# A change to a kernel

A Trainium2 kernel in raw Bass. Each change is traced through the code before it is run; then its result is given, and at the end why.

## The inputs

From the reference program:

~~~python
D_MODEL = 1024
BATCH = 1
SEQ = 256
DEPTH = 1
DEC_BATCH = 8
DEC_SEQ = 4
PAST_LEN = 2048
PAGE_SIZE = 128
MIX_DIM = D_MODEL
RWKV_DIM = MIX_DIM // 2
HEAD_DIM = 64
RWKV_HEADS = RWKV_DIM // HEAD_DIM
CONV_DIM = MIX_DIM - RWKV_DIM
CONV_WIDTH = 31
DECAY_LORA = 64
AAA_LORA = 64
GATE_LORA = 128
VRES_LORA = 32
SHIFT_DIM = 3 * RWKV_DIM + DECAY_LORA + AAA_LORA + GATE_LORA
PROJ_DIM = SHIFT_DIM + 2 * CONV_DIM
N_EXPERTS = 32
TOP_K = 4
D_FF = D_MODEL
SWIGLU_LIMIT = 7.0
SWIGLU_ALPHA = 1.702
EXPERT_BLOCK = 128
LN_EPS = 1e-5
GN_EPS = 64e-5
DEEPNORM_ALPHA = (2 * DEPTH) ** 0.25
DEEPNORM_BETA = (8 * DEPTH) ** -0.25
kernel_name = "rwkv7_conformer_conv_moe_deepnorm_adaln_step"
~~~

The reference program's inputs, by name, type and shape:

~~~text
x_prompt: float32 [1, 256, 1024]
x_sample: float32 [8, 4, 1024]
state_wkv: float32 [1, 8, 8, 64, 64]
state_shift: float32 [1, 8, 1792]
state_conv: float32 [1, 8, 30, 512]
c_prompt: float32 [1, 1024]
c_sample: float32 [8, 1024]
w_in: float32 [1, 1024, 2816]
tm_mu: float32 [1, 1792]
w0: float32 [1, 512]
w2: float32 [1, 64, 512]
a0: float32 [1, 512]
a2: float32 [1, 64, 512]
g2: float32 [1, 128, 512]
v0: float32 [0, 512]
v1: float32 [0, 512, 32]
v2: float32 [0, 32, 512]
k_k: float32 [1, 512]
k_a: float32 [1, 512]
r_k: float32 [1, 8, 64]
lnx_g: float32 [1, 512]
lnx_b: float32 [1, 512]
conv_w: float32 [1, 31, 512]
conv_b: float32 [1, 512]
conv_ln_g: float32 [1, 512]
conv_ln_b: float32 [1, 512]
w_out: float32 [1, 1024, 1024]
ada_w: float32 [1, 1024, 6144]
ada_b: float32 [1, 6144]
ln1_g: float32 [1, 1024]
ln1_b: float32 [1, 1024]
ln2_g: float32 [1, 1024]
ln2_b: float32 [1, 1024]
router_w: float32 [1, 1024, 32]
router_b: float32 [1, 32]
w_gu: float32 [1, 32, 1024, 2048]
b_gu: float32 [1, 32, 2048]
w_dn: float32 [1, 32, 1024, 1024]
b_dn: float32 [1, 32, 1024]
~~~

## The kernel

This version passes the check below. Parts that the changes do not touch are left out, as marked.

~~~python
from contextlib import ExitStack
import concourse.bass as bass
from concourse import mybir
F32 = mybir.dt.float32
I32 = mybir.dt.int32
U32 = mybir.dt.uint32
ALU = mybir.AluOpType
ACT = mybir.ActivationFunctionType
AX = mybir.AxisListType.X
P = 128
D = 1024
KD = D // P
NPR = 256
NB, NT = 8, 4
NS = NB * NT
N = NPR + NS
TILES = [(0, P), (P, P), (NPR, NS)]
H, HD = 8, 64
CH = 4
SH = 14
ZB = 22
EXT = 1 + NPR + NB * (1 + NT)
TAPS = 31
PC = TAPS - 1 + NPR
SC = TAPS - 1 + NT
UW = PC + NB * SC
L = 32
E = 32
FF = D
C = 64
MAXIT = E + (N * 4) // (C + 1)
END_BANKS = [0, 3, 4, 5, 6, 7]
VECTOR_SUM = (0, 1)
ALPHA = 2.0 ** 0.25
C0 = 0.6065306597126334
SHIFT_ORDER = [4, 5, 6, 7, 12, 13, 0, 1, 2, 3, 8, 9, 10, 11]
Z_K, Z_LORA, Z_R = CH, CH + 2, 2 * CH + 2
POOL_CH = 2
WB = 6
NORM_STEPS = [("stats", 0), ("stats", 1), ("factors", 0), ("stats", 2), ("factors", 1), ("out", 0), ("factors", 2),
              ("out", 1), ("out", 2)]
LN_EPS, GN_EPS = 1e-5, 64e-5
LIMIT, SWI = 7.0, 1.702
def columns(*widths):
    at, table = 0, {}
    for name, width in widths:
        table[name] = at
        at += width
    return table, at
PAR, NPAR = columns(("mu", SH), ("w0", CH), ("a0", CH), ("kk", CH), ("ka", CH), ("rk", CH), ("lg", CH), ("lb", CH),
                    ("cw", CH * TAPS), ("cb", CH), ("cg", CH), ("cbt", CH), ("adab", 2 * KD))
CST, NCST = columns(("ident", P), ("tri", 2 * P), ("low", P), ("tri_s", 2 * NS), ("low_s", NS), ("scan", N),
                    ("head", P), ("c512", P), ("sel", P + NS), ("before", P), ("ones", P),
                    ("slot", C), ("bmask", NB), ("item", MAXIT + 1))
def rounds(t):
    return 4 if t < 2 else 1
SLOTS = 10
FIRST = 4
PER_LOOP = 5
PEELED = E % PER_LOOP
FILLS = 6 * PER_LOOP // SLOTS
def place(j, c):
    p = FIRST + 6 * j + c
    return p % SLOTS, p // SLOTS + (p % SLOTS >= FIRST)
def psum_units():
# ... lines 66 to 75 left out
            if m < rounds(t):
                names += [f"NT{t}_{m}_{g}" for g in range(2)]
            names += [f"TT{t}_{m}_{g}" for g in range(2)]
        names += [f"W{t}", f"ZA{t}", f"ZV{t}"]
        if t < 2:
            for q in range(4):
                names += [f"U{t}_{q}_0", f"U{t}_{q}_1", f"Y{t}_{q}_0", f"Y{t}_{q}_1", f"S{t}_{q}"]
        else:
            names += ["cv", "UY0", "UY1", "Us"] + [f"Ss{b}" for b in range(CH)]
        names += [f"Y{t}"]
    names += [f"gm{b}" for b in range(CH)] + [f"gv{b}" for b in range(CH)]
    names += [f"{x}_{t}_{j}" for x in ("g1", "mix") for t in range(3) for j in range(2) if (x, t) != ("g1", 1)]
    for t in range(3):
        names += [f"{x}_{t}_{j}" for x in ("sc2", "sh2") for j in range(2)] if t != 1 else []
        names += [f"hT{t}_{j}" for j in range(2)] + [f"lg{t}"]
    names += ["rank0", "rank1", "rank2", "count", "gt0", "gt1", "gt2"]
    table = {n: (i % 7, i // 7) for i, n in enumerate(names)}
    table.update(row0=(7, 0), row1=(7, 1))
    return table
class Counted:
    def __init__(self, eng, step):
        self.eng, self.step, self.n = eng, step, {}
    def __call__(self, ins, sem=None, wait=True):
        sem = self.step if sem is None else sem
        self.n[sem.name] = self.n.get(sem.name, 0) + 1
        ins.then_inc(sem, 1)
        if wait:
            self.eng.wait_ge(sem, self.n[sem.name])
def build(nc, io):
    unit = psum_units()
    with ExitStack() as ctx:
        def sem(name):
            return ctx.enter_context(nc.semaphore(name))
        arena = ctx.enter_context(nc.sbuf_tensor("arena", [P, 53000], F32))
        cumi = ctx.enter_context(nc.sbuf_tensor("cumi", [P, E + 1], I32))
        item_i = ctx.enter_context(nc.sbuf_tensor("item_i", [P, MAXIT + 1], I32))
        top_i = ctx.enter_context(nc.sbuf_tensor("top_i", [P, 3, 8], U32))
        slot_i = ctx.enter_context(nc.sbuf_tensor("slot_i", [P, 12], U32))
        ps = ctx.enter_context(nc.psum_tensor("ps", [P, 8, 512], F32))
        y_dram = nc.dram_tensor("y_slots", (MAXIT * C, D), F32, kind="Internal").ap()
        res_dram = nc.dram_tensor("residual", (3, P, D), F32, kind="Internal").ap()
        gate2_dram = nc.dram_tensor("gate2_rows", (9, 2, 512), F32, kind="Internal").ap()
        def at(off, *shape):
            n = 1
            for s in shape:
                n *= s
            a = arena[:, off:off + n]
            if len(shape) == 2:
                a = a.rearrange("p (a b) -> p a b", a=shape[0])
            if len(shape) == 3:
                a = a.rearrange("p (a b c) -> p a b c", a=shape[0], b=shape[1])
            return a
        W = CH * N
# ... lines 129 to 132 left out
        o += NPAR
        cst = at(o, NCST)
        o += NCST
        h2 = at(o, 3, D)
        o += 3 * D
        gslot = at(o, 3, E)
        o += 3 * E
        gates = at(o, 3, 4)
        o += 12
        gT = at(o, N)
        o += N
        small = at(o, 400)
        o += 400
        moe0 = o
# ... lines 147 to 149 left out
        o += 4 * P
        pick = at(o, 3, C)
        o += 3 * C
        sel_e = at(o, C)
        o += C
        gateS, sigS, linS, actS, yS = [at(o + 512 * i, 512) for i in range(5)]
        actT = at(o + 2560, 4, P)
        gS = at(40960 + NPAR + CST["tri"], 512)
        item_m, item_f = at(o, MAXIT + 1, E), at(o + 2048, MAXIT + 1)
        assert o + 3072 <= 53000
# ... lines 160 to 168 left out
        AR = at(25216, CH, 2, N)
# ... lines 170 to 186 left out
        ada_buf = [at(32768 + i * 4096, KD, 512) for i in range(2)]
        ada_first = ada_buf + [at(16640 + i * 4096, KD, 512) for i in range(2)]
        win_buf = [at(25216 + i * 1024, KD, P) for i in range(WB)]
        w_out = at(32768, KD, D)
        lora = at(moe0 + 512, 2, 512)
        shift_in = at(moe0, SH, NB)
        shift_out = at(moe0 + 6144, SH, 9)
        cvr = at(MK0 + 3072, N)
        omk = small[:, 0:CH]
        xin, lnp, xa, tA = at(0, 3, D), at(3072, 2, D), at(5120, 3, D), at(moe0 + 2304, 2, D)
        oh, mk, lgt, Gd, ohs = at(11264, 12, E), at(11648, 3, E), at(11744, 3, E), at(11840, 3, E), at(moe0 + 2 * FF, 12, E)
        rw, rb, h2T = at(12288, KD, E), at(12544, E), at(moe0, KD, N)
        stats = small[:, 320:356].rearrange("p (t a b) -> p t a b", t=3, a=2)
        mv, rstd, nmr = small[:, 356:362].rearrange("p (t a) -> p t a", t=3), small[:, 362:365], small[:, 365:368]
        top_v, idxf, esum = small[:, 20:28], small[:, 28:36], small[:, 40:41]
        e4 = small[:, 236:248].rearrange("p (t k) -> p t k", t=3)
        cnt, npf, npt, cumf = small[:, 48:80], small[:, 80:112], small[:, 112:144], small[:, 144:177]
        sidx, slotv = small[:, 180:192], small[:, 192:288]
        yg, fr = at(0, 12, D), at(36352, 3, D)
        fx, fg, fln, bdn = at(24576, 3, D), at(27648, 2, D), at(30720, 2, D), at(32768, D)
        dgate = at(34816, 12, P)
        def c_(name, w, n=P, p0=0):
            return cst[p0:p0 + n, CST[name]:CST[name] + w]
        def p_(name, i):
            return par[:, PAR[name] + i:PAR[name] + i + 1]
        ident = c_("ident", P)
        def smp(a):
            return a.rearrange("p (b t) -> p b t", b=NB)
        filled = [sem(f"bank{b}_filled") for b in range(8)]
        emptied = [sem(f"bank{b}_emptied") for b in range(8)]
        (conv_rest_done, cond_in, sum_ready, norm_ready, normed, dgate_ready, prod_done, router_in, zero_ready, ring_free, var_ready, root_ready, params_in, x_in, rows_in, ada_used, states_in, lora_in, wkv_in, wout_in, tail_in, moe_in, csig_ready, cs_ready,
         h_ready, zm_ready, tanh_ready, gsig_ready, u_ready, sq_ready, rk_ready, cum_ready, exp_ready, tilde_ready,
         st_ready, tt0_ready, zr_ready, um_ready, conv_done, ysq_ready, yc_ready, cvc_ready, cvsq_ready, cvn_ready,
         cvsg_ready, cat_ready, x1_ready, h2_ready, delta_ready, e4_ready, mask_ready, gd_ready, shift_ready,
         table_ready, stored, spilled, vstep, astep) = [sem(n) for n in (
             "conv_rest_done cond_in sum_ready norm_ready normed dgate_ready conv_products router_in zero_ready ring_free var_ready root_ready params_in x_in rows_in ada_used states_in lora_in wkv_in wout_in tail_in moe_in csig_ready cs_ready "
             "h_ready zm_ready tanh_ready gsig_ready u_ready sq_ready rk_ready cum_ready exp_ready tilde_ready "
             "st_ready tt0_ready zr_ready um_ready conv_done ysq_ready yc_ready cvc_ready cvsq_ready cvn_ready "
             "cvsg_ready cat_ready x1_ready h2_ready delta_ready e4_ready mask_ready gd_ready shift_ready "
             "table_ready stored spilled vector_step scalar_step").split()]
        first_in = [sem(f"ada_first_in{i}") for i in range(4)]
        ada_in = [sem(f"ada_in{i}") for i in range(2)]
        win_in = [sem(f"win_in{i}") for i in range(WB)]
        chunk_in = [sem(f"place{i}_in") for i in range(SLOTS)]
        (slot_ready, pick_ready, sel_ready, gathered, rows_read, tokens_turned, hTe_ready, gu_done, gate_ready, lin_ready, sig_ready, prod_ready, act_ready,
         act_turned, actT_ready, dn_done, y_out, y_stored, final_in, bias_ready, out_ready, fstep) = [
             sem(n) for n in ("slot_ready pick_ready sel_ready gathered rows_read tokens_turned hTe_ready gu_done gate_ready lin_ready sig_ready "
                              "prod_ready act_ready act_turned actT_ready dn_done y_out y_stored final_in bias_ready "
                              "out_ready final_step").split()]
        rowsg_in = [sem(f"rows_gathered{t}") for t in range(3)]
        def evicted(eng, name):
            b, i = unit[name]
            eng.wait_ge(emptied[b], i + 1)
        def arrived(eng, name):
            b, i = unit[name]
            eng.wait_ge(filled[b], i + 1)
            return ps[:, b, :]
        def read(ins, name):
            ins.then_inc(emptied[unit[name][0]], 1)
            return name
        block = ctx.enter_context(nc.Block())
        @block.sync
        def _(sp):
            sp.dma_start(cT, io["cT"]).then_inc(cond_in, 16)
            def load_ada(n):
                if n < 6:
                    arrived(sp, "first")
                elif n == 9:
                    arrived(sp, "row0")
                else:
                    sp.wait_ge(ada_used, n - 5 - (n > 9))
                sp.dma_start(ada_buf[n % 2], io["ada"][n]).then_inc(ada_in[n % 2], 16)
            for n in range(4):
                sp.dma_start(ada_first[n], io["ada"][n]).then_inc(first_in[n], 16)
                if n == 1:
                    sp.dma_start(cst, io["cst"]).then_inc(params_in, 16)
                    sp.dma_start(par, io["par"]).then_inc(params_in, 16)
            sp.dma_start(hT, io["xT"]).then_inc(x_in, 16)
# ... lines 265 to 282 left out
            for j in range(2):
                sp.dma_start(y_dram[E * C:MAXIT * C, 512 * j:512 * j + 512].rearrange("(p a) n -> p a n", p=64),
                             zero[0:64, :].unsqueeze(1).to_broadcast([64, MAXIT - E, 512])).then_inc(y_stored, 16)
            sp.wait_ge(shift_ready, 2)
            sp.dma_start(io["shift_out"], shift_out).then_inc(stored, 16)
# ... lines 288 to 311 left out
            for i in range(2):
                sp.dma_start(lnp[:, i, :], io["ln"][i:i + 1, :].to_broadcast([P, D])).then_inc(tail_in, 16)
            sp.dma_start(rw, io["rw"]).then_inc(tail_in, 16)
            sp.dma_start(rb[0:1, :], io["rb"]).then_inc(tail_in, 16)
            wg, wd = io["w_gu"], io["w_dn"]
            def load(j, chunks, i=0):
                for c in chunks:
                    s = place(j, c)[0]
                    if c < 4:
                        to, w, n = gu_at[s], wg, 256
                    else:
                        to, w, n = dn_at[s], wd, 512
                    r0 = n * (c % 4)
                    sp.dma_start(to, w[bass.ds(i * PER_LOOP + j, 1), r0:r0 + n, :].rearrange("e (k p) n -> p (e k) n", p=P)
                                 ).then_inc(chunk_in[s], 16)
            def items_through(e):
                return sp.value_load(cumi[0:1, bass.ds(e, 1)], min_val=1, max_val=MAXIT)
# ... lines 329 to 338 left out
            load(1, (0, 1, 3))
            sp.wait_ge(table_ready, 5)
            for n in ("gt0", "gt1", "gt2"):
                arrived(sp, n)
# ... lines 343 to 358 left out
            g2 = gate2_dram.rearrange("c j n -> c (j n)")
            sp.dma_start(fg[:, 0, :], g2[0:1, :].to_broadcast([P, D])).then_inc(final_in, 16)
            for b in range(NB):
                sp.dma_start(fg[NT * b:NT * b + NT, 1, :], g2[1 + b:2 + b, :].to_broadcast([NT, D])).then_inc(final_in, 16)
            for i in range(2):
                sp.dma_start(fln[:, i, :], io["ln"][2 + i:3 + i, :].to_broadcast([P, D])).then_inc(final_in, 16)
            for t, (a, n) in enumerate(TILES):
                sp.wait_ge(out_ready, t + 1)
# ... lines 367 to 369 left out
        def _(pool):
# ... lines 371 to 374 left out
            def windows(k):
                yield (products[:, :, 0:NPR], ue[:, 0:POOL_CH, bass.ds(k, NPR)],
                       taps[:, 0:POOL_CH, bass.ds(k, 1)].to_broadcast([P, POOL_CH, NPR]))
                for c in range(POOL_CH):
                    us = ue[:, c, PC:UW].rearrange("p (b s) -> p b s", b=NB)
                    yield (smp(products[:, c, NPR:N]), us[:, :, bass.ds(k, NT)],
                           taps[:, c, bass.ds(k, 1)].unsqueeze(2).to_broadcast([P, NB, NT]))
# ... lines 382 to 386 left out
            with pool.Fori(0, TAPS) as k:
# ... lines 388 to 392 left out
                pool.wait_ge(conv_done, k + 2)
            pool.wait_ge(table_ready, 5)
            total = pool.value_load(cumi[0:1, E:E + 1], min_val=0, max_val=MAXIT)
            mark = small[:, 314:315]
# ... lines 397 to 411 left out
        def _(pe):
            def open_(name):
                b, i = unit[name]
                if i:
                    pe.wait_ge(emptied[b], i)
                return ps[:, b, :]
            def close(ins, name):
                ins.then_inc(filled[unit[name][0]], 1)
            def mm(out, lhsT, rhs, first=True, last=True):
                return nc.tensor.matmul(out, lhsT, rhs, start=first, stop=last)
            def turn(out, src, n=P):
                return nc.tensor.transpose(out, src, ident[0:n, 0:n])
            pe.wait_ge(cs_ready, 1)
# ... lines 425 to 455 left out
            def project(b):
                q = open_(f"z{b}")
                pe.wait_ge(win_in[b % WB], 16 * (b // WB + 1))
                for k in range(KD):
                    last = mm(q[:, 0:N], win_buf[b % WB][:, k, :], hT[:, k, :], k == 0, k == KD - 1)
                close(last, f"z{b}")
# ... lines 462 to 651 left out
            def picks(p0, t):
                c0, n = (0, P) if t < 2 else (P, NS)
                return c_("sel", P + NS, 9, p0)[:, c0:c0 + n]
            def spread(name, r, j, t):
                close(mm(open_(name)[0:TILES[t][1], :], picks(32 * j, t), rows[32 * j:32 * j + 9, r, :]), name)
# ... lines 657 to 662 left out
            for part, k0 in enumerate((CH, 0)):
                pe.wait_ge(cat_ready, CH * (part + 1))
                for t, (a, n) in enumerate(TILES):
                    for j in range(2):
                        name = f"mix_{t}_{j}"
                        q = ps[:, unit[name][0], :] if part else open_(name)
                        for k in range(k0, k0 + CH):
                            last = mm(q[0:n, :], cat[:, k, a:a + n], w_out[:, k, 512 * j:512 * j + 512],
# ... lines 671 to 674 left out
            for t, (a, n) in enumerate(TILES):
# ... lines 676 to 680 left out
                for j in range(2):
                    pe.wait_ge(h2_ready, 2 * t + j + 1)
                    q = open_(f"hT{t}_{j}")
                    for b in range(4):
                        last = turn(q[:, n * b:n * b + n], h2[0:n, t, 512 * j + P * b:512 * j + P * b + P], n)
                    close(last, f"hT{t}_{j}")
                for j in range(2):
                    evicted(pe, f"hT{t}_{j}")
                q = open_(f"lg{t}")
                for k in range(KD):
                    mm(q[0:n, 0:E], h2T[:, k, a:a + n], rw[:, k, :], k == 0, False)
                close(mm(q[0:n, 0:E], c_("ones", n, 1), rb[0:1, :], False, True), f"lg{t}")
            pe.wait_ge(mask_ready, 3)
            for t, (a, n) in enumerate(TILES):
                q = open_(f"rank{t}")
                for s in range(t):
                    mm(q[0:n, 0:E], c_("ones", n), mk[:, s, :], s == 0, False)
                close(mm(q[0:n, 0:E], c_("before", n, n), mk[0:n, t, :], t == 0, True), f"rank{t}")
            q = open_("count")
            for t, (a, n) in enumerate(TILES):
                last = mm(q[:, 0:E], c_("ones", P, n), mk[0:n, t, :], t == 0, t == 2)
            close(last, "count")
            pe.wait_ge(gd_ready, 3)
            for t, (a, n) in enumerate(TILES):
                close(turn(open_(f"gt{t}")[0:E, 0:n], Gd[0:n, t, :], n), f"gt{t}")
            for name in ("rank0", "rank1", "rank2", "count", "gt0", "gt1", "gt2"):
                evicted(pe, name)
            pe.wait_ge(table_ready, 5)
            pe.wait_ge(moe_in, 16)
            qG, qT, qY, qH = ps[:, 0, :], ps[:, 3, :], ps[:, 4, :], ps[:, 5, :]
            def gather(it):
                pe.wait_ge(pick_ready, it + 1)
                for t, (a, n) in enumerate(TILES):
                    for j in range(2):
                        last = mm(qG[64 * j:64 * j + 64, :], pick[0:n, t, :], h2[0:n, t, 512 * j:512 * j + 512],
                                  t == 0, t == 2)
                last.then_inc(gathered, 1)
            def bias(it):
                pe.wait_ge(gate_ready, it + 1)
                pe.wait_ge(lin_ready, it + 1)
                pe.wait_ge(sel_ready, it + 1)
                for x in range(2):
                    for j in range(2):
                        mm(ps[64 * j:64 * j + 64, 1 + x, :], sel_e[0:E, :],
                           b_gu[0:E, FF * x + 512 * j:FF * x + 512 * j + 512], True, False)
            def turn_tokens(it):
                pe.wait_ge(rows_read, it + 1)
                for b in range(4):
                    last = turn(qH[:, P * b:P * b + P], gS[:, P * b:P * b + P])
                last.then_inc(tokens_turned, 1)
            gather(0)
            bias(0)
            turn_tokens(0)
            def expert(j, i=0):
                e = i * PER_LOOP + j
                first = pe.value_load(cumi[0:1, bass.ds(e, 1)], min_val=0, max_val=MAXIT)
                end = pe.value_load(cumi[0:1, bass.ds(e + 1, 1)], min_val=0, max_val=MAXIT)
                with pe.Fori(first, end) as it:
                    pe.wait_ge(hTe_ready, it + 1)
                    for k in range(KD):
                        s, fills = place(j, k // 2)
                        if k % 2 == 0:
                            pe.wait_ge(chunk_in[s], i * (16 * FILLS) + 16 * fills)
                        for x in range(2):
                            for h in range(2):
                                last = mm(ps[64 * h:64 * h + 64, 1 + x, :], hTe[:, k % 4, C * (k // 4):C * (k // 4) + C],
                                          gu_at[s][:, k % 2, FF * x + 512 * h:FF * x + 512 * h + 512], False, k == KD - 1)
                    last.then_inc(gu_done, 1)
                    gather(it + 1)
                    pe.wait_ge(act_ready, it + 1)
                    for b in range(4):
                        last = turn(qT[:, P * b:P * b + P], actS[:, P * b:P * b + P])
                    last.then_inc(act_turned, 1)
                    bias(it + 1)
                    turn_tokens(it + 1)
                    pe.wait_ge(actT_ready, it + 1)
                    pe.wait_ge(y_out, it + 1)
                    for k in range(KD):
                        s, fills = place(j, 4 + k // 4)
                        if k % 4 == 0:
                            pe.wait_ge(chunk_in[s], i * (16 * FILLS) + 16 * fills)
                        for h in range(2):
                            last = mm(qY[64 * h:64 * h + 64, :], actT[:, k % 4, C * (k // 4):C * (k // 4) + C],
                                      dn_at[s][:, k % 4, 512 * h:512 * h + 512], k == 0, k == KD - 1)
                    last.then_inc(dn_done, 1)
            for j in range(PEELED):
                expert(j)
            with pe.Fori(0, E // PER_LOOP) as i:
                for j in range(PEELED, PEELED + PER_LOOP):
                    expert(j, i)
            total = pe.value_load(cumi[0:1, E:E + 1], min_val=1, max_val=MAXIT)
            pe.wait_ge(y_out, total + 1)
            pe.wait_ge(moe_in, 32)
            for t, (a, n) in enumerate(TILES):
                for j in range(2):
                    last = mm(ps[0:n, END_BANKS[2 * t + j], :], gT[0:E, a:a + n], bdn[0:E, 512 * j:512 * j + 512],
                              True, (t, j) == VECTOR_SUM)
                    if (t, j) == VECTOR_SUM:
                        last.then_inc(bias_ready, 1)
            pe.wait_ge(dgate_ready, 12)
            for t, (a, n) in enumerate(TILES):
                pe.wait_ge(rowsg_in[t], 64)
                for j in range(2):
                    if (t, j) == VECTOR_SUM:
                        continue
                    for k in range(4):
                        last = mm(ps[0:n, END_BANKS[2 * t + j], :], dgate[0:n, 4 * t + k, 0:n],
                                  yg[0:n, 4 * t + k, 512 * j:512 * j + 512], False, k == 3)
                    last.then_inc(sum_ready, 1)
        @block.scalar
        def _(act):
# ... lines 792 to 794 left out
            def root(x):
                roots.append(0)
                act.wait_ge(var_ready, len(roots))
                run(f(x, x, ACT.Sqrt), root_ready, wait=False)
# ... lines 799 to 801 left out
            def keep(p):
                b = SHIFT_ORDER[p]
                q = arrived(act, f"z{p}")
                run(nc.scalar.copy(zs[:, b, 1:1 + NPR], q[:, 0:NPR]), wait=False)
                read(nc.scalar.copy(smp_ext(zs[:, b, 1 + NPR:EXT])[:, :, 1:1 + NT], smp(q[:, NPR:N])), f"z{p}")
            def glu_gate(c):
                u = f"z{SH + 2 * c}"
                read(f(usg[:, c, :], arrived(act, u)[:, 0:N], ACT.Sigmoid), u)
# ... lines 810 to 835 left out
            for t, (a, n) in enumerate(TILES):
# ... lines 837 to 840 left out
                for m in range(1, rounds(t) + 1):
# ... lines 842 to 844 left out
                    for g in range(2):
                        if m < rounds(t):
                            u = f"NT{t}_{m}_{g}"
                            read(nc.scalar.copy(NTb[m % 2][0:n, g, :], arrived(act, u)[0:n, 0:CH * n]), u)
                read(nc.scalar.copy(W1[0:n, :], arrived(act, f"W{t}")[0:n, :]), f"W{t}")
                q = arrived(act, f"ZA{t}")
                if t < 2:
                    read(nc.scalar.copy(ZAT, q), f"ZA{t}")
                    for c in range(4):
                        for g in range(2):
                            pr = slice(64 * g, 64 * g + 64)
                            u = f"Y{t}_{c}_{g}"
                            read(nc.scalar.copy(YT[pr, :, a + L * c:a + L * c + L],
                                                arrived(act, u)[pr, 0:CH * L].rearrange("p (b n) -> p b n", b=CH)), u)
                else:
                    read(nc.scalar.copy(ZR[:, :, 0, :], q[:, 0:CH * n].rearrange("p (b n) -> p b n", b=CH)), f"ZA{t}")
                    root(cvr)
                    for g in range(2):
                        pr = slice(64 * g, 64 * g + 64)
                        qv = arrived(act, f"UY{g}")[:, 0:2 * CH * NS].rearrange("p (b a n) -> p b a n", b=CH, a=2)
                        run(nc.scalar.copy(Utr[pr, :, :], qv[pr, :, 0, :]), wait=False)
                        read(nc.scalar.copy(YT[pr, :, NPR:N], qv[pr, :, 1, :]), f"UY{g}")
                    for b in range(CH):
                        act.wait_ge(cvn_ready, b + 1)
# ... lines 869 to 874 left out
            def normalise(x, t, n):
                normed_n.append(0)
                act.wait_ge(norm_ready, len(normed_n))
                run(f(x, x, ACT.Identity, scale=rstd[0:n, t:t + 1], bias=nmr[0:n, t:t + 1]), normed, wait=False)
            for i, t in enumerate((0, 2)):
                n = TILES[t][1]
                for j in range(2):
                    u = f"g1_{t}_{j}"
                    read(nc.scalar.copy(tA[0:n, i, 512 * j:512 * j + 512], arrived(act, u)[0:n, :]), u)
            for kind, t in NORM_STEPS:
                a, n = TILES[t]
                if kind == "stats":
                    root(rstd[0:n, t:t + 1])
                elif kind == "factors":
                    normalise(xa[0:n, t, :], t, n)
            for t, (a, n) in enumerate(TILES):
                for j in range(2):
                    u = f"hT{t}_{j}"
                    read(nc.scalar.copy(h2T[:, 4 * j:4 * j + 4, a:a + n],
                                        arrived(act, u)[:, 0:4 * n].rearrange("p (b n) -> p b n", b=4)), u)
                u = f"lg{t}"
                read(nc.scalar.copy(lgt[0:n, t, :], arrived(act, u)[0:n, 0:E]), u)
                for i in ((), (0,), (1, 2))[t]:
                    act.wait_ge(delta_ready, i + 1)
                    m = TILES[i][1]
                    run(f(e4[0:m, i, :], e4[0:m, i, :], ACT.Exp), e4_ready, wait=False)
            for t, (a, n) in enumerate(TILES):
                read(nc.scalar.copy(gT[0:E, a:a + n], arrived(act, f"gt{t}")[0:E, 0:n]), f"gt{t}")
            nc.scalar.copy(small[:, 315:316], small[:, 313:314]).then_inc(y_out, 1)
            act.wait_ge(table_ready, 5)
            total = act.value_load(cumi[0:1, E:E + 1], min_val=1, max_val=MAXIT)
            act.wait_ge(gathered, 1)
            nc.scalar.copy(gS, ps[:, 0, :]).then_inc(rows_read, 1)
            with act.Fori(0, total) as it:
                act.wait_ge(gate_ready, it + 2)
                f(sigS, gateS, ACT.Sigmoid, scale=SWI).then_inc(sig_ready, 1)
                act.wait_ge(gathered, it + 2)
                nc.scalar.copy(gS, ps[:, 0, :]).then_inc(rows_read, 1)
                act.wait_ge(dn_done, it + 1)
                act.wait_ge(y_stored, it * 32 + 32)
                nc.scalar.copy(yS, ps[:, 4, :]).then_inc(y_out, 1)
                act.wait_ge(y_out, it + 2)
                for j in range(2):
                    act.dma_start(y_dram[bass.ds(it * C, C), 512 * j:512 * j + 512],
                                  yS[64 * j:64 * j + 64, :]).then_inc(y_stored, 16)
            for kind, t in NORM_STEPS:
                a, n = TILES[t]
                if kind == "stats":
# ... lines 923 to 926 left out
        def _(dve):
            run = Counted(dve, vstep)
            V = nc.vector
            tt, ts, stt = V.tensor_tensor, V.tensor_scalar, V.scalar_tensor_tensor
            def free(ins, name):
                read(ins, name)
                evicted(dve, name)
            def ask_root(count):
                count(V.memset(small[:, 313:314], 0.0), var_ready, wait=False)
                roots.append(0)
                return len(roots)
            def invert_root(x, count=run):
                n = ask_root(count)
                dve.wait_ge(root_ready, n)
                count(V.reciprocal(x, x))
            roots = []
            run(V.memset(zs[:, :, 0:1], 0.0))
            run(V.memset(gslot, -1.0))
            dve.wait_ge(cond_in, 16)
            dve.wait_ge(csig_ready, 1)
            run(tt(cs, cs, cT, ALU.mult), cs_ready)
            dve.wait_ge(params_in, 32)
            run(ts(omk, par[:, PAR["ka"]:PAR["ka"] + CH], -1.0, 1.0, ALU.mult, ALU.add))
            q = arrived(dve, "first")
            for j in range(4):
# ... lines 952 to 954 left out
                else:
                    run(ins, wait=False)
            ab = par[:, PAR["adab"]:PAR["adab"] + 16].unsqueeze(2).to_broadcast([P, 16, 9])
            for j in range(4):
                u = f"modT{j}"
# ... lines 960 to 970 left out
            def condition_rows(r):
                if r == 0:
                    dve.wait_ge(rows_in, 64)
                q = arrived(dve, f"row{r}")
                for j in range(4):
                    s = slice(32 * j, 32 * j + 9)
                    ins = tt(rows[s, r, :], q[s, :], adab[s, r, :], ALU.add)
                    if j == 3:
                        free(ins, f"row{r}")
                    else:
                        run(ins, wait=False)
# ... lines 982 to 985 left out
            def shift(p):
                b = SHIFT_ORDER[p]
                evicted(dve, f"z{p}")
                run(tt(dprev[:, 0:NPR], zs[:, b, 0:NPR], zs[:, b, 1:1 + NPR], ALU.subtract), wait=False)
                run(tt(smp(dprev[:, NPR:N]), zse[b][:, :, 0:NT], zse[b][:, :, 1:1 + NT], ALU.subtract))
                run(stt(zm[:, b, 0:NPR], dprev[:, 0:NPR], p_("mu", b), zs[:, b, 1:1 + NPR], ALU.mult, ALU.add), wait=False)
                run(stt(smp(zm[:, b, NPR:N]), smp(dprev[:, NPR:N]), p_("mu", b), zse[b][:, :, 1:1 + NT], ALU.mult,
                        ALU.add), zm_ready)
            def glu(c):
                evicted(dve, f"z{SH + 2 * c}")
                u = f"z{SH + 2 * c + 1}"
                q = arrived(dve, u)
                run(tt(ue[:, c, TAPS - 1:PC], q[:, 0:NPR], usg[:, c, 0:NPR], ALU.mult), u_ready)
                us = ue[:, c, PC:UW].rearrange("p (b s) -> p b s", b=NB)
                run(tt(us[:, :, TAPS - 1:SC], smp(q[:, NPR:N]), smp(usg[:, c, NPR:N]), ALU.mult), u_ready)
                read(V.memset(small[:, 310:311], 0.0), u)
# ... lines 1002 to 1074 left out
            for t, (a, n) in enumerate(TILES):
# ... lines 1076 to 1079 left out
                if t == 2:
# ... lines 1081 to 1083 left out
                    free(tt(cv, cv, arrived(dve, "cm")[:, 0:N].unsqueeze(1).to_broadcast([P, CH, N]), ALU.subtract), "cm")
                    run(V.memset(small[:, 312:313], 0.0), cvc_ready, wait=False)
                TTb = [at(nbuf[4 + y], 2, CH, n) for y in range(2)]
                for h in range(H):
# ... lines 1088 to 1128 left out
                    def spread_samples(b, i, x):
                        for g in range(2):
                            hs = slice(HD * (2 * b + g), HD * (2 * b + g) + HD)
                            run(tt(masked[b % 2][0:NS, i, g, :].rearrange("p (s v) -> p s v", s=NB),
                                   x[:, hs].unsqueeze(1).to_broadcast([NS, NB, HD]), bm, ALU.mult), um_ready)
# ... lines 1134 to 1164 left out
            for b in range(CH):
                free(tt(YT[:, b, :], YT[:, b, :], arrived(dve, f"gm{b}")[:, 0:N], ALU.subtract), f"gm{b}")
                run(V.memset(small[:, 311:312], 0.0), yc_ready, wait=False)
            for b in range(CH):
                free(ts(yrs[:, b, :], arrived(dve, f"gv{b}")[:, 0:N], GN_EPS, None, ALU.add), f"gv{b}")
            y_root = ask_root(run)
            dve.wait_ge(root_ready, y_root)
# ... lines 1172 to 1177 left out
            def norm_step(kind, t, x, g, b, step, ready):
                n = TILES[t][1]
                r1, m1 = rstd[0:n, t:t + 1], nmr[0:n, t:t + 1]
                if kind == "stats":
                    for j in range(2):
                        step(V.bn_stats(stats[0:n, t, j, :], x[:, 512 * j:512 * j + 512]), wait=(j == 1))
                    step(V.bn_aggr(mv[0:n, t, :], stats[0:n, t, :, :]))
                    step(ts(r1, mv[0:n, t, 1:2], LN_EPS, None, ALU.add))
                    asked[t] = ask_root(step)
                elif kind == "factors":
# ... lines 1188 to 1195 left out
            def mixed(t):
                n = TILES[t][1]
                for j in range(2):
                    js = slice(512 * j, 512 * j + 512)
                    evicted(dve, f"g1_{2 * (t // 2)}_{j}")
                    u = f"mix_{t}_{j}"
                    free(tt(xa[0:n, t, js], tA[0:n, t // 2, js], arrived(dve, u)[0:n, :], ALU.mult), u)
                run(stt(xa[0:n, t, :], xin[0:n, t, :], ALPHA, xa[0:n, t, :], ALU.mult, ALU.add))
            def modulated(t):
                n = TILES[t][1]
                for j in range(2):
                    js = slice(512 * j, 512 * j + 512)
                    u = f"sc2_{2 * (t // 2)}_{j}"
                    run(stt(h2[0:n, t, js], arrived(dve, u)[0:n, :], 1.0, xa[0:n, t, js], ALU.add, ALU.mult))
                for j in range(2):
                    js = slice(512 * j, 512 * j + 512)
                    u = f"sh2_{2 * (t // 2)}_{j}"
                    run(tt(h2[0:n, t, js], h2[0:n, t, js], arrived(dve, u)[0:n, :], ALU.add), h2_ready)
                if t > 0:
                    for i, x in enumerate(("sc2", "sh2")):
                        for j in range(2):
                            c0 = 224 + 4 * t + 2 * i + j
                            read(V.memset(small[:, c0:c0 + 1], 0.0), f"{x}_{2 * (t // 2)}_{j}")
            def choose_experts(t):
                n = TILES[t][1]
                u = f"lg{t}"
                evicted(dve, u)
                run(V.max(top_v[0:n, :], lgt[0:n, t, :]))
                run(V.max_index(top_i[0:n, t, :], top_v[0:n, :], lgt[0:n, t, :]))
                run(V.tensor_copy(idxf[0:n, :], top_i[0:n, t, :]))
                run(ts(e4[0:n, t, :], top_v[0:n, 0:4], top_v[0:n, 0:1], None, ALU.subtract), delta_ready)
                o4 = oh[0:n, 4 * t:4 * t + 4, :]
                run(tt(o4, c_("item", E, n).unsqueeze(1).to_broadcast([n, 4, E]),
                       idxf[0:n, 0:4].unsqueeze(2).to_broadcast([n, 4, E]), ALU.is_equal))
                run(tt(mk[0:n, t, :], o4[:, 0, :], o4[:, 1, :], ALU.add))
                run(tt(mk[0:n, t, :], mk[0:n, t, :], o4[:, 2, :], ALU.add))
                run(tt(mk[0:n, t, :], mk[0:n, t, :], o4[:, 3, :], ALU.add), mask_ready)
            def weigh_experts(t):
                n = TILES[t][1]
                o4 = oh[0:n, 4 * t:4 * t + 4, :]
                dve.wait_ge(e4_ready, t + 1)
                run(V.tensor_reduce(esum[0:n, :], e4[0:n, t, :], AX, ALU.add))
                run(V.reciprocal(esum[0:n, :], esum[0:n, :]))
                run(ts(gates[0:n, t, :], e4[0:n, t, :], esum[0:n, :], None, ALU.mult))
                run(ts(Gd[0:n, t, :], o4[:, 0, :], gates[0:n, t, 0:1], None, ALU.mult))
                for k in range(1, 4):
                    run(stt(Gd[0:n, t, :], o4[:, k, :], gates[0:n, t, k:k + 1], Gd[0:n, t, :], ALU.mult, ALU.add),
                        gd_ready if k == 3 else None)
            dve.wait_ge(tail_in, 16 * 7)
            for kind, t in NORM_STEPS:
                if kind == "stats":
                    mixed(t)
                norm_step(kind, t, xa[0:TILES[t][1], t, :], lnp[:, 0, :], lnp[:, 1, :], run, x1_ready)
                if kind == "out":
                    modulated(t)
                    if t:
                        choose_experts(t - 1)
            weigh_experts(0)
            choose_experts(2)
            weigh_experts(1)
            weigh_experts(2)
            free(V.tensor_copy(cnt, arrived(dve, "count")[:, 0:E]), "count")
            run(ts(npf, cnt, float(C), 1.0, ALU.is_gt, ALU.add))
            for i in range(2, (N - 1) // C + 1):
                run(ts(npt, cnt, float(C * i), None, ALU.is_gt))
                run(tt(npf, npf, npt, ALU.add))
            run(V.memset(cumf[:, 0:1], 0.0))
            run(V.tensor_tensor_scan(cumf[:, 1:E + 1], c_("ones", E), npf, 0.0, ALU.mult, ALU.add))
            for t, (a, n) in enumerate(TILES):
                s = slotv[0:n, 0:E]
                u = f"rank{t}"
                free(stt(s, cumf[0:n, 0:E], float(C), arrived(dve, u)[0:n, 0:E], ALU.mult, ALU.add), u)
                run(stt(gslot[0:n, t, :], s, 1.0, mk[0:n, t, :], ALU.add, ALU.mult))
                run(ts(gslot[0:n, t, :], gslot[0:n, t, :], -1.0, None, ALU.add))
                o4 = ohs[0:n, 4 * t:4 * t + 4, :]
                run(tt(o4, oh[0:n, 4 * t:4 * t + 4, :], s.unsqueeze(1).to_broadcast([n, 4, E]), ALU.mult))
                run(V.tensor_reduce(sidx[0:n, 4 * t:4 * t + 4], o4, AX, ALU.add))
                run(V.tensor_copy(slot_i[0:n, 4 * t:4 * t + 4], sidx[0:n, 4 * t:4 * t + 4]), table_ready)
            run(V.tensor_copy(cumi[:, :], cumf), table_ready)
            run(tt(item_m, c_("item", MAXIT + 1).unsqueeze(2).to_broadcast([P, MAXIT + 1, E]),
                   cumf[:, 1:E + 1].unsqueeze(1).to_broadcast([P, MAXIT + 1, E]), ALU.is_ge))
            run(V.tensor_reduce(item_f, item_m, AX, ALU.add))
            run(ts(item_i[:, :], item_f, float(E - 1), None, ALU.min), table_ready)
            slot = c_("slot", C)
            for i, m in enumerate((gate_ready, lin_ready)):
                V.memset(small[:, 316 + i:317 + i], 0.0).then_inc(m, 1)
            def choose(it):
                e = dve.value_load(item_i[0:1, bass.ds(it, 1)], min_val=0, max_val=E - 1)
                ts(slot, slot, float(C), None, ALU.add).then_inc(slot_ready, 1)
                dve.wait_ge(slot_ready, it + 1)
                tt(pick, gslot[:, :, bass.ds(e, 1)].to_broadcast([P, 3, C]),
                   slot.unsqueeze(1).to_broadcast([P, 3, C]), ALU.is_equal).then_inc(pick_ready, 1)
                V.tensor_copy(sel_e[0:E, :], cst[0:E, bass.ds(e + CST["ident"], 1)].to_broadcast([E, C])
                              ).then_inc(sel_ready, 1)
            choose(0)
            total = dve.value_load(cumi[0:1, E:E + 1], min_val=1, max_val=MAXIT)
            with dve.Fori(0, total) as it:
                dve.wait_ge(tokens_turned, it + 1)
                V.tensor_copy(hTe, ps[:, 5, :].rearrange("p (b c) -> p b c", b=4)).then_inc(hTe_ready, 1)
                choose(it + 1)
                dve.wait_ge(gu_done, it + 1)
                ts(gateS, ps[:, 1, :], LIMIT, None, ALU.min).then_inc(gate_ready, 1)
                ts(linS, ps[:, 2, :], LIMIT, -LIMIT, ALU.min, ALU.max).then_inc(lin_ready, 1)
                dve.wait_ge(sig_ready, it + 1)
                tt(gateS, gateS, sigS, ALU.mult).then_inc(prod_ready, 1)
                dve.wait_ge(prod_ready, it + 1)
                stt(actS, linS, 1.0, gateS, ALU.add, ALU.mult).then_inc(act_ready, 1)
                dve.wait_ge(act_turned, it + 1)
                V.tensor_copy(actT, ps[:, 3, :].rearrange("p (b c) -> p b c", b=4)).then_inc(actT_ready, 1)
            fin = Counted(dve, fstep)
            dve.wait_ge(gu_done, total)
            for t, (a, n) in enumerate(TILES):
                for k in range(4):
                    ts(dgate[0:n, 4 * t + k, 0:n], ident[0:n, 0:n], gates[0:n, t, k:k + 1], None, ALU.mult
                       ).then_inc(dgate_ready, 1)
            dve.wait_ge(final_in, 16 * 14)
            for kind, t in NORM_STEPS:
                n = TILES[t][1]
                if kind == "stats":
                    for j in (1, 0):
                        js = slice(512 * j, 512 * j + 512)
                        x, q = fr[0:n, t, js], ps[0:n, END_BANKS[2 * t + j], :]
                        if (t, j) == VECTOR_SUM:
                            dve.wait_ge(bias_ready, 1)
# ... lines 1320 to 1329 left out
def smp_ext(a):
    return a.rearrange("p (b t) -> p b t", b=NB)
def kernel(**inputs):
# ... lines 1333 to 1337 left out
    def blocks(v):
        v = v.reshape(v.shape[:-1] + (-1, P))
        return np.moveaxis(v, (-1, -2), (0, 1))
    cst = np.zeros((P, NCST), f)
    def put(name, a):
        cst[0:a.shape[0], CST[name]:CST[name] + a.shape[1]] = a
    i = np.arange(P)
    same = (i[:, None] // L) == (i[None, :] // L)
    put("ident", np.eye(P, dtype=f))
    put("tri", np.concatenate([same & (i[:, None] < i[None, :]), same & (i[:, None] <= i[None, :])], 1).astype(f))
    put("low", (same & (i[:, None] > i[None, :])).astype(f))
# ... lines 1349 to 1355 left out
    put("scan", np.tile(reset, (P, 1)))
# ... lines 1357 to 1366 left out
    put("slot", np.tile(np.arange(C, dtype=f) - C, (P, 1)))
    put("item", np.tile(np.arange(MAXIT + 1, dtype=f), (P, 1)))
# ... lines 1369 to 1375 left out
    def cols(w, width):
        return w.reshape(KD, P, -1, width).transpose(2, 1, 0, 3)
# ... lines 1378 to 1380 left out
    arrays = {
        "cst": cst, "par": par, "cT": blocks(cond), "xT": blocks(tokens), "x": tokens,
        "adab_rows": np.stack([np.tile(ada_b[[4 + g, 8 + g]][None], (9, 1, 1)) for g in range(4)]),
# ... lines 1384 to 1398 left out
    io = {k[3:]: nc.dram_tensor(k, v.shape, mybir.dt.from_np(v.dtype), kind="ExternalInput").ap()
          for k, v in arrays.items()}
    for k, shape in outs.items():
        io[k] = nc.dram_tensor(f"out_{k}", shape, F32, kind="ExternalOutput").ap()
# ... lines 1403 to 1415 left out
~~~

## The check

Each version is built for the chip and then run in the instruction-level simulator with its race detector on. The run must end, and the outputs must be finite and agree with the reference within bounds. A version can fail by a data race, a semaphore race, a deadlock, NaN or inf, wrong values, a read of memory that it has not written, or a refusal by the build. The simulator fills memory that was never written with NaN and refuses most reads of bytes that still belong to an earlier tile. The race detector takes semaphore waits and drains, with what follows from them, as order. Queue order serves between TensorE's matmuls and transposes, except in the row-tile case below; on another engine it does not order a compute instruction's write after an earlier compute instruction's read, whatever the distance. It also counts as data races, when nothing orders them, two engines on one PSUM bank and 32-partition quadrant, reads included; two matmuls from different row tiles of one tiling mode into one bank and quadrant; and two Pool instructions in which different Q7 cores both read or both write the same 16 partitions, the cores being counted from each operand's start partition. A wait on an engine's compute instruction covers its earlier compute instructions. Most reads of SBUF or PSUM bytes last written under another tensor's name are refused, padding included.

## Change 1, to the kernel above

~~~diff
--- before.py
+++ after.py
@@ -88,9 +88,9 @@
     for t in range(3):
         names += [f"{x}_{t}_{j}" for x in ("sc2", "sh2") for j in range(2)] if t != 1 else []
         names += [f"hT{t}_{j}" for j in range(2)] + [f"lg{t}"]
-    names += ["rank0", "rank1", "rank2", "count", "gt0", "gt1", "gt2"]
+    names += ["rank0", "rank1", "rank2", "count"]
     table = {n: (i % 7, i // 7) for i, n in enumerate(names)}
-    table.update(row0=(7, 0), row1=(7, 1))
+    table.update(row0=(7, 0), row1=(7, 1), gt0=(7, 2), gt1=(7, 3), gt2=(7, 4))
     return table
 class Counted:
     def __init__(self, eng, step):
@@ -199,7 +199,7 @@
         stats = small[:, 320:356].rearrange("p (t a b) -> p t a b", t=3, a=2)
         mv, rstd, nmr = small[:, 356:362].rearrange("p (t a) -> p t a", t=3), small[:, 362:365], small[:, 365:368]
         top_v, idxf, esum = small[:, 20:28], small[:, 28:36], small[:, 40:41]
-        e4 = small[:, 236:248].rearrange("p (t k) -> p t k", t=3)
+        e4 = small[:, 370:382].rearrange("p (t k) -> p t k", t=3)
         cnt, npf, npt, cumf = small[:, 48:80], small[:, 80:112], small[:, 112:144], small[:, 144:177]
         sidx, slotv = small[:, 180:192], small[:, 192:288]
         yg, fr = at(0, 12, D), at(36352, 3, D)
@@ -700,12 +700,8 @@
             for t, (a, n) in enumerate(TILES):
                 last = mm(q[:, 0:E], c_("ones", P, n), mk[0:n, t, :], t == 0, t == 2)
             close(last, "count")
-            pe.wait_ge(gd_ready, 3)
-            for t, (a, n) in enumerate(TILES):
-                close(turn(open_(f"gt{t}")[0:E, 0:n], Gd[0:n, t, :], n), f"gt{t}")
-            for name in ("rank0", "rank1", "rank2", "count", "gt0", "gt1", "gt2"):
+            for name in ("rank0", "rank1", "rank2", "count"):
                 evicted(pe, name)
-            pe.wait_ge(table_ready, 5)
             pe.wait_ge(moe_in, 16)
             qG, qT, qY, qH = ps[:, 0, :], ps[:, 3, :], ps[:, 4, :], ps[:, 5, :]
             def gather(it):
@@ -731,6 +727,10 @@
             gather(0)
             bias(0)
             turn_tokens(0)
+            pe.wait_ge(gd_ready, 3)
+            for t, (a, n) in enumerate(TILES):
+                close(turn(open_(f"gt{t}")[0:E, 0:n], Gd[0:n, t, :], n), f"gt{t}")
+            pe.wait_ge(table_ready, 5)
             def expert(j, i=0):
                 e = i * PER_LOOP + j
                 first = pe.value_load(cumi[0:1, bass.ds(e, 1)], min_val=0, max_val=MAXIT)
@@ -898,13 +898,13 @@
                     act.wait_ge(delta_ready, i + 1)
                     m = TILES[i][1]
                     run(f(e4[0:m, i, :], e4[0:m, i, :], ACT.Exp), e4_ready, wait=False)
+            nc.scalar.copy(small[:, 315:316], small[:, 313:314]).then_inc(y_out, 1)
+            act.wait_ge(gathered, 1)
+            nc.scalar.copy(gS, ps[:, 0, :]).then_inc(rows_read, 1)
             for t, (a, n) in enumerate(TILES):
                 read(nc.scalar.copy(gT[0:E, a:a + n], arrived(act, f"gt{t}")[0:E, 0:n]), f"gt{t}")
-            nc.scalar.copy(small[:, 315:316], small[:, 313:314]).then_inc(y_out, 1)
             act.wait_ge(table_ready, 5)
             total = act.value_load(cumi[0:1, E:E + 1], min_val=1, max_val=MAXIT)
-            act.wait_ge(gathered, 1)
-            nc.scalar.copy(gS, ps[:, 0, :]).then_inc(rows_read, 1)
             with act.Fori(0, total) as it:
                 act.wait_ge(gate_ready, it + 2)
                 f(sigS, gateS, ACT.Sigmoid, scale=SWI).then_inc(sig_ready, 1)
@@ -1214,7 +1214,7 @@
                 if t > 0:
                     for i, x in enumerate(("sc2", "sh2")):
                         for j in range(2):
-                            c0 = 224 + 4 * t + 2 * i + j
+                            c0 = 378 + 4 * t + 2 * i + j
                             read(V.memset(small[:, c0:c0 + 1], 0.0), f"{x}_{2 * (t // 2)}_{j}")
             def choose_experts(t):
                 n = TILES[t][1]
@@ -1253,7 +1253,6 @@
             weigh_experts(0)
             choose_experts(2)
             weigh_experts(1)
-            weigh_experts(2)
             free(V.tensor_copy(cnt, arrived(dve, "count")[:, 0:E]), "count")
             run(ts(npf, cnt, float(C), 1.0, ALU.is_gt, ALU.add))
             for i in range(2, (N - 1) // C + 1):
@@ -1262,11 +1261,25 @@
             run(V.memset(cumf[:, 0:1], 0.0))
             run(V.tensor_tensor_scan(cumf[:, 1:E + 1], c_("ones", E), npf, 0.0, ALU.mult, ALU.add))
             for t, (a, n) in enumerate(TILES):
-                s = slotv[0:n, 0:E]
+                s = slotv[0:n, E * t:E * t + E]
                 u = f"rank{t}"
                 free(stt(s, cumf[0:n, 0:E], float(C), arrived(dve, u)[0:n, 0:E], ALU.mult, ALU.add), u)
                 run(stt(gslot[0:n, t, :], s, 1.0, mk[0:n, t, :], ALU.add, ALU.mult))
                 run(ts(gslot[0:n, t, :], gslot[0:n, t, :], -1.0, None, ALU.add))
+            slot = c_("slot", C)
+            for i, m in enumerate((gate_ready, lin_ready)):
+                V.memset(small[:, 316 + i:317 + i], 0.0).then_inc(m, 1)
+            def choose(it, e):
+                ts(slot, slot, float(C), None, ALU.add).then_inc(slot_ready, 1)
+                dve.wait_ge(slot_ready, it + 1)
+                tt(pick, gslot[:, :, bass.ds(e, 1)].to_broadcast([P, 3, C]),
+                   slot.unsqueeze(1).to_broadcast([P, 3, C]), ALU.is_equal).then_inc(pick_ready, 1)
+                V.tensor_copy(sel_e[0:E, :], cst[0:E, bass.ds(e + CST["ident"], 1)].to_broadcast([E, C])
+                              ).then_inc(sel_ready, 1)
+            choose(0, 0)
+            weigh_experts(2)
+            for t, (a, n) in enumerate(TILES):
+                s = slotv[0:n, E * t:E * t + E]
                 o4 = ohs[0:n, 4 * t:4 * t + 4, :]
                 run(tt(o4, oh[0:n, 4 * t:4 * t + 4, :], s.unsqueeze(1).to_broadcast([n, 4, E]), ALU.mult))
                 run(V.tensor_reduce(sidx[0:n, 4 * t:4 * t + 4], o4, AX, ALU.add))
@@ -1276,23 +1289,11 @@
                    cumf[:, 1:E + 1].unsqueeze(1).to_broadcast([P, MAXIT + 1, E]), ALU.is_ge))
             run(V.tensor_reduce(item_f, item_m, AX, ALU.add))
             run(ts(item_i[:, :], item_f, float(E - 1), None, ALU.min), table_ready)
-            slot = c_("slot", C)
-            for i, m in enumerate((gate_ready, lin_ready)):
-                V.memset(small[:, 316 + i:317 + i], 0.0).then_inc(m, 1)
-            def choose(it):
-                e = dve.value_load(item_i[0:1, bass.ds(it, 1)], min_val=0, max_val=E - 1)
-                ts(slot, slot, float(C), None, ALU.add).then_inc(slot_ready, 1)
-                dve.wait_ge(slot_ready, it + 1)
-                tt(pick, gslot[:, :, bass.ds(e, 1)].to_broadcast([P, 3, C]),
-                   slot.unsqueeze(1).to_broadcast([P, 3, C]), ALU.is_equal).then_inc(pick_ready, 1)
-                V.tensor_copy(sel_e[0:E, :], cst[0:E, bass.ds(e + CST["ident"], 1)].to_broadcast([E, C])
-                              ).then_inc(sel_ready, 1)
-            choose(0)
             total = dve.value_load(cumi[0:1, E:E + 1], min_val=1, max_val=MAXIT)
             with dve.Fori(0, total) as it:
                 dve.wait_ge(tokens_turned, it + 1)
                 V.tensor_copy(hTe, ps[:, 5, :].rearrange("p (b c) -> p b c", b=4)).then_inc(hTe_ready, 1)
-                choose(it + 1)
+                choose(it + 1, dve.value_load(item_i[0:1, bass.ds(it + 1, 1)], min_val=0, max_val=E - 1))
                 dve.wait_ge(gu_done, it + 1)
                 ts(gateS, ps[:, 1, :], LIMIT, None, ALU.min).then_inc(gate_ready, 1)
                 ts(linS, ps[:, 2, :], LIMIT, -LIMIT, ALU.min, ALU.max).then_inc(lin_ready, 1)
~~~

### Trace

Step 1, the hunks in order.
- psum_units: gt0, gt1, gt2 leave the 7-bank rotation and become bank 7, uses 2, 3, 4.
- e4 moves from small 236:248 to 370:382.
- PE: the gt transposes and the waits gd_ready 3 and table_ready 5 move behind gather(0), bias(0) and turn_tokens(0). The eviction list shrinks to rank0-2 and count.
- ScalarE: the y_out seed copy and the first gS copy move ahead of the gt copies and table_ready 5.
- Marker memsets move from 224+4t+2i+j to 378+4t+2i+j.
- VectorE: weigh_experts(2) comes later; slotv gets a slice per t; the slot, gate_ready and lin_ready set-up and choose(0, 0) come between two halves of the t loop. choose takes e as an argument.

Step 2, bank 7 counts. `open_` waits emptied[7] >= 2 for gt0, then 3, then 4. condition_rows frees row0 and row1 once each, giving 2. ScalarE's `read` gives 3, 4, 5. SP's `arrived` for the gt units needs filled[7] 3, 4, 5, which PE's `close` supplies after two row closes. emptied[7] has incrementers on two engines, but gt0 is written only after VectorE's two, so ScalarE's come later. The gt names ended the list, so no other unit shifts.

Step 3, does gather(0) meet a bank still being read? The last seven rotating names are hT2_0, hT2_1, lg2, rank0, rank1, rank2, count: one per bank 0-6. Formerly the gt units took the first three of those banks. Now hT2_0 and hT2_1 are closed by `evicted(pe, f"hT{t}_{j}")`. lg2 has no eviction wait on PE. However, PE waits mask_ready 3, incremented in choose_experts(2) after `evicted(dve, u)` with u = lg2. ScalarE's read of lg2 is therefore ordered. The other four have explicit waits, so banks 0, 1, 2, 5 are free.

Step 4, small, 400 columns. slotv is 192:288; slices are 192:224, 224:256, 256:288. The old e4 (236:248) and old markers (228-235) would have collided, and both moved. e4 is now 370:382. Markers are 382-385 for t=1 and 386-389 for t=2. nmr ends at 368. These ranges are disjoint and below 400. Names inside left-out lines cannot be checked here.

Step 5, choose(0, 0). Is item 0 always expert 0? `ts(npf, cnt, float(C), 1.0, ALU.is_gt, ALU.add)` gives each expert at least 1 item, so cum end of expert 0 >= 1 and item_f[0] = 0. The constant is right. gslot is complete: rows t=0..2 are written through `run`, and absent partitions hold -1. slot starts at -64..-1 and becomes 0..63; slot_ready 1 orders the read. bass.ds(0, 1) and ds(0 + CST["ident"], 1) are in bounds.

Step 6, memory of pick and sel_e. They were first written after ohs was dead; now ohs is written after pick. ohs is at moe0+2048, 384 words, ending moe0+2432. The line placing what precedes pick is left out, but `o += 4*P` directly before pick, and b_gu being 2*FF wide at rows 0:E, fit b_gu at moe0 and hTe at moe0+2048, pick at moe0+2560, sel_e at moe0+2752. item_m then starts at 2816 (50*32 = 1600 words). pick and sel_e touch neither. tA does overlap pick, but mixed() read it long before through `free`. The first hTe write is in the VectorE loop, after ohs is finished with.

Step 7, VectorE afterwards. weigh_experts(2) waits e4_ready 3; ScalarE issues the exps for i = 1, 2 at t = 2 before any moved line, and delta_ready 3 came from choose_experts(2). esum reuse is serial through `run`. The second half loop reads s slices whose writer was followed by `evicted` inside `free`, which waits on that instruction's own increment. Does choose(1) overwrite slot, pick or sel_e too early? It follows tokens_turned 1; PE reached that after pick_ready 1, gather(0) and bias(0), and bias waited sel_ready 1. All reads are covered. In the last trip ds(total, 1) is at most 49 of 50 columns, and item_i was waited on by `run`.

Step 8, ScalarE. The seed copy reads small 313. VectorE's last pre-MoE write of it is the t=2 stats request, which `root` waited for through var_ready. The next write is in the final phase, long after loop traffic from ScalarE. gS overlays tri, low, tri_s, low_s (480 words) and 32 words of scan; gathered 1 follows pick_ready 1 and all earlier PE and VectorE work, so old readers are done. A second gS write at it = 0 waits gathered 2, issued by PE after turn_tokens(0). Hence no race from the missing table_ready wait, and value_load still follows table_ready 5. gT is written before later y_out increments, which PE awaits before its bias matmuls; the same covers bank 7's reuse through END_BANKS.

Step 9, cycles. PE gather(0) needs pick_ready 1, reached with ranks and count only. turn_tokens(0) needs rows_read 1, from ScalarE after gathered 1, before any gt wait. gt0 needs gd_ready 3, from VectorE without PE help. gt1 needs ScalarE's gt0 copy. VectorE's loop needs tokens_turned 1, already available. That ring closes nowhere.

Step 10, does moe_in close a ring? PE now waits moe_in 16 before the gt transposes, while SP waits `arrived` on gt0-gt2 after table_ready 5. If the b_gu load were issued after those SP waits, the kernel would deadlock. The SP lines around it (329-338 and 343-358) are left out. ohs is put at moe0 + 2*FF, just past the b_gu footprint, which makes sense only if b_gu lands while ohs is live, before table_ready 5. The printed layout thus points to an early load, though the line itself is unseen.

Step 11, SP's later loads over oh, mk and Gd (11264-11936). table_ready 5 follows the last oh read and the gslot work, and gt2 filled follows PE's read of Gd. Both guards remain meaningful with gt later. PE's value_load of cumi follows table_ready 5, placed before expert(0). The transposes into bank 7 do not touch the open accumulations in banks 1 and 2, since `first_mm` clears bits only in the written bank, as the Trainium skill's PSUM page states.

Step 12, weighing. No printed line yields a fault. The riskiest new ordering is PE's moe_in 16 wait ahead of the gt units SP waits on, closed only by inference from ohs's address. The riskiest accesses are gather(0) and, into a bank last held by lg2, bias(0), the latter closed by `pe.wait_ge(mask_ready, 3)`. The forecast is a pass, with deadlock the main residual.

Verdict before the run: it passes the check (chance of passing: 84 in 100).

### Result

The version passed the check.

## Why change 1 passed

A near version failed with a data race:

~~~text
RaceCondition: Single-core race (core 0)
WRITE(arena) without proper synchronization with prior op WRITE(arena) which is Activation instruction #146, but this WRITE is only synchronized with Activation instructions through #145.
Prior Instruction I-3590 : ACT Activation wait:S[delta_ready]>=3 out=[dt.float32@arena_set+46556:[[53000, 32], [1, 4]]] in=[dt.float32@arena_set+46556:[[53000, 32], [1, 4]], 0, 1, 0] func=ActivationFunctionType.Exp  update:S[e4_ready]++1
[cut]
~~~

From that version to this one:

~~~diff
--- before.py
+++ after.py
@@ -200,5 +200,5 @@
         mv, rstd, nmr = small[:, 356:362].rearrange("p (t a) -> p t a", t=3), small[:, 362:365], small[:, 365:368]
         top_v, idxf, esum = small[:, 20:28], small[:, 28:36], small[:, 40:41]
-        e4 = small[:, 236:248].rearrange("p (t k) -> p t k", t=3)
+        e4 = small[:, 370:382].rearrange("p (t k) -> p t k", t=3)
         cnt, npf, npt, cumf = small[:, 48:80], small[:, 80:112], small[:, 112:144], small[:, 144:177]
         sidx, slotv = small[:, 180:192], small[:, 192:288]
@@ -1215,5 +1215,5 @@
                     for i, x in enumerate(("sc2", "sh2")):
                         for j in range(2):
-                            c0 = 224 + 4 * t + 2 * i + j
+                            c0 = 378 + 4 * t + 2 * i + j
                             read(V.memset(small[:, c0:c0 + 1], 0.0), f"{x}_{2 * (t // 2)}_{j}")
             def choose_experts(t):
~~~

The easiest place to break was the `slotv` growth. `s = slotv[0:n, E * t:E * t + E]` now uses small 192:224, 224:256 and 256:288, where one slice, 192:224, served all t. The old `e4`, small 236:248, lies inside the t = 1 slice. The same change moves `weigh_experts(2)`, with its wait `e4_ready` 3, behind the first half of the t loop, so VectorE writes that slice with only `e4_ready` 2 behind it.

`e4 = small[:, 370:382]` keeps this right. It starts past `nmr`, which ends at 368, and clear of every slice.

The near version keeps 236:248. Its message names the ScalarE Exp with `wait:S[delta_ready]>=3`, 32 partitions and 4 elements in place at 46556. That is `e4[0:m, 2, :]`, small 244:248. The later WRITE is ordered only through Activation #145. It is likely the t = 1 `stt` into `slotv`; the message does not print it. The rule is the message's and the check's: two engines writing the same bytes need semaphore order.

In the kernel before the change, the single slice and the earlier `e4_ready` 3 wait both protected these bytes.

On a chip. No chip run of this version is shown, and a pass in the simulator leaves that open.

The trace in hindsight. The forecast was right. Step 4 decided it: it lists the slices, says the old e4 (236:248) "would have collided", and checks 370:382 against 368 and 400. The near run confirms that collision. Step 4 does not name the ordering lost; Step 7 records that `weigh_experts(2)` waits `e4_ready` 3 without tying it to the `slotv` write.

Step 6 guessed hTe, pick and sel_e offsets from left-out lines. Step 10 inferred the place of the `moe_in` load from the address of `ohs`; the pass settles that no deadlock arises in the simulator. Step 11 rested on SP loads that are not printed. Step 12 ranked the `moe_in` wait and `gather(0)` as riskiest, not the `slotv` slices; its residual deadlock did not occur.

To carry over. When a scratch view starts using columns it had reserved but never touched, compare the new range with every other view of that buffer, and check whether a wait that ordered the other engine's writes has moved behind the new write.
